# A change to a kernel

A Trainium2 kernel in Tile. Each change is traced through the code before it is run; then its result is given, and at the end why.

## The inputs

From the reference program:

~~~python
D_MODEL = 1024
BATCH = 1
SEQ = 512
DEPTH = 1
HEAD_DIM = 64
NSA_HEADS = D_MODEL // 2 // HEAD_DIM
NSA_KV_GROUPS = 2
CMP_BLOCK = 32
CMP_STRIDE = 16
CMP_HIDDEN = 256
SEL_BLOCK = 64
SEL_TOPN = 16
NSA_WINDOW = 512
SWA_HEADS = D_MODEL // 2 // HEAD_DIM
SWA_KV_HEADS = 2
SWA_WINDOW = 128
REL_BUCKETS = 32
REL_MAX_DIST = 128
MEM_LEN = 256
XATTN_HEADS = 4
XATTN_HEAD_DIM = D_MODEL // XATTN_HEADS
D_FF = ((8 * D_MODEL // 3 + 127) // 128) * 128
NSA_WIDTH = NSA_HEADS * HEAD_DIM
NSA_KV_WIDTH = NSA_KV_GROUPS * HEAD_DIM
SWA_WIDTH = SWA_HEADS * HEAD_DIM
SWA_KV_WIDTH = SWA_KV_HEADS * HEAD_DIM
IN_WIDTH = NSA_WIDTH + 6 * NSA_KV_WIDTH + 3 * NSA_HEADS + SWA_WIDTH + 2 * SWA_KV_WIDTH + 2 * D_MODEL
Q_BLOCK = 128
EPS = 1e-6
NEG_INF = -1e30
FORCE = 1e4
kernel_name = 'hybrid_nsa_swa_sink_macaron_layer'
~~~

The reference program's inputs, by name, type and shape:

~~~text
x: float32 [1, 512, 1024]
mem: float32 [1, 256, 1024]
norm_ffn1: float32 [1, 1024]
w1_gate: float32 [1, 1024, 2816]
w1_up: float32 [1, 1024, 2816]
w1_down: float32 [1, 2816, 1024]
norm_mix: float32 [1, 1024]
w_in: float32 [1, 1024, 4120]
cmp_pe_k: float32 [1, 32, 64]
cmp_w1_k: float32 [1, 2048, 256]
cmp_w2_k: float32 [1, 256, 64]
cmp_pe_v: float32 [1, 32, 64]
cmp_w1_v: float32 [1, 2048, 256]
cmp_w2_v: float32 [1, 256, 64]
attn_sinks: float32 [1, 8]
rel_bias: float32 [32, 16]
w_up_a: float32 [1, 512, 1024]
w_up_b: float32 [1, 512, 1024]
w_out: float32 [1, 1024, 1024]
norm_xattn: float32 [1, 1024]
norm_mem: float32 [1, 1024]
w_xq: float32 [1, 1024, 1024]
w_xkv: float32 [1, 1024, 2048]
w_xo: float32 [1, 1024, 1024]
norm_ffn2: float32 [1, 1024]
w2_gate: float32 [1, 1024, 2816]
w2_up: float32 [1, 1024, 2816]
w2_down: float32 [1, 2816, 1024]
norm_final: float32 [1024]
~~~

## The kernel

This version passes the check below. Parts that the changes do not touch are left out, as marked.

~~~python
import math
from contextlib import ExitStack
import numpy as np
import concourse.bass as bass
import concourse.tile as tile
from concourse import mybir
from concourse._compat import with_exitstack
F32 = mybir.dt.float32
F32R = mybir.dt.float32r
AF = mybir.ActivationFunctionType
ALU = mybir.AluOpType
AX = mybir.AxisListType
PSUM = bass.MemoryType.PSUM
P = 128
D = 1024
S = 512
KT = D // P
NT = S // P
FF = 2816
FT = FF // P
MEM = 256
MT = MEM // P
NCMP = 31
EPS = 1e-6
NEG = -1e30
BIG = 3.0e38
SA = 912
FA = 1040
FB = 384
VC = 408
DOWN = (8, 8, 6)
OFF = (0, 128, 384, 768)
NB = 30
AHEAD = 40
LB = 3
PB = 3
STEP = 512
SCALE_V = (128, 512)
QA = 4
QB0 = 14
QB = 2
UP0 = 2
UPD = 2
WA = 27
SLOT_A = "STSffTSfPSTSfPTffPfP"
SLOT_B = "fSSfTTSfffPP"
GRP = ((0,), (1,), (2, 3))
@with_exitstack
def hybrid_layer(ctx: ExitStack, tc: tile.TileContext, a: dict):
    nc = tc.nc
    V, A, T = nc.vector, nc.scalar, nc.tensor
    g = ctx.enter_context(tc.tile_pool(name="g", bufs=1))
    ps = ctx.enter_context(tc.tile_pool(name="ps", bufs=1, space=PSUM))
    def bank(tag):
        n = {"d": 3, "s": 2, "t": 2, "o": 1}[tag]
        return ps.tile([P, 512], F32, tag=tag, name=f"ps_{tag}", bufs=n)
    def f32(ap):
        return ap.bitcast(F32)
    def big(dt, name):
        return g.tile([P, S], dt, tag="B", name=name, bufs=NB)
    def raw_tile():
        return g.tile([P, 1024], F32, tag="wr", name="wr", bufs=3)
    def split(h, l, src):
        A.activation(h, src, AF.Copy)
        V.tensor_sub(l, src, f32(h))
    def wpair():
        return (g.tile([P, 1024], F32R, tag="wh", name="wh", bufs=2),
                g.tile([P, 1024], F32R, tag="wl", name="wl", bufs=2))
    def wload(src, cols=1024):
        raw = raw_tile()
        nc.sync.dma_start(raw[:, :cols], src)
        h, l = wpair()
        with tc.high_priority(offset=AHEAD):
            for c in range(0, cols, STEP):
                e = min(cols, c + STEP)
                split(h[:, c:e], l[:, c:e], raw[:, c:e])
        return h, l
    def dense_steps(out, chunks, mh, ml, first=None):
        total = 3 * sum(n for _, n in chunks)
        i = k = 0
        for src, n in chunks:
            h, l = first or wload(src, n * P)
            for kk in range(n):
                c = slice(kk * P, (kk + 1) * P)
                for w, m in ((h, mh[k]), (h, ml[k]), (l, mh[k])):
                    yield T.matmul(out, w[:, c], m, start=i == 0, stop=i == total - 1)
                    i += 1
                k += 1
    def dense(*args):
        for _ in dense_steps(*args):
            pass
    x = [big(F32, f"x{k}") for k in range(KT)]
    def load_x(k):
        nc.sync.dma_start(x[k], a["x"][k * P:(k + 1) * P, :])
    raw0 = [raw_tile(), raw_tile()]
    src0 = [a["w1_gate"][0], a["w1_up"][0]]
    gains = g.tile([P, 6 * KT], F32, name="gains")
    nc.scalar.dma_start(gains, a["gains"])
    def load_w(i, c0, c1):
        nc.sync.dma_start(raw0[i][:, c0:c1], src0[i][:, c0:c1])
    load_w(0, 0, 256)
    load_x(0)
    load_w(1, 0, 256)
    load_x(1)
    load_w(0, 256, 1024)
    load_x(2)
    load_w(1, 256, 1024)
    for k in range(3, KT):
        load_x(k)
    ident = g.tile([P, P], F32, name="ident")
    nc.gpsimd.dma_start(ident, a["ident"])
    ones = g.tile([P, 1], F32, name="ones")
    V.memset(ones, 1.0)
    xh = [g.tile([P, S], F32R, name=f"xh{k}") for k in range(KT)]
    xl = [g.tile([P, S], F32R, name=f"xl{k}") for k in range(KT)]
    class Norm:
        def __init__(self, width, tag, nsq=1, tsq=None, tacc=None):
            self.tsq = tsq or ("sq" + tag, nsq)
            self.tacc = tacc or ("acc" + tag, 1)
            self.w = width
            self.n = width // P
            self.tag = tag
            self.acc = None
        def feed(self, pool, src):
            sq = pool.tile([P, self.w], F32, tag=self.tsq[0], name="sq", bufs=self.tsq[1])
            A.activation(sq[:, :self.w], src, AF.Square)
            if self.acc is None:
                self.acc = pool.tile([P, self.w], F32, tag=self.tacc[0], name="acc", bufs=self.tacc[1])
                V.tensor_copy(self.acc[:, :self.w], sq[:, :self.w])
            else:
                V.tensor_add(self.acc[:, :self.w], self.acc[:, :self.w], sq[:, :self.w])
        def sums(self):
            st = bank("t")
            for j in range(self.n):
                T.matmul(st[:, j:j + 1], self.acc[:, j * P:(j + 1) * P], ones, start=True, stop=True)
            return st
        def sums2(self, more, c0):
            st = bank("t")
            n = more.shape[1] // P
            for i, (src, o) in enumerate(((self.acc, c0), (more, 0))):
                for j in range(n):
                    T.matmul(st[:, j:j + 1], src[:, o + j * P:o + (j + 1) * P], ones,
                             start=i + j == 0, stop=i == 1, skip_group_check=True)
            return st
        def rstd(self, st, n):
            v = g.tile([P, NT], F32, tag="nv", name="nv", bufs=2)[:, :n]
            r = g.tile([P, NT], F32, tag="nr" + self.tag, name="nr", bufs=2)[:, :n]
            e = g.tile([P, NT], F32, tag="ne", name="ne", bufs=2)[:, :n]
            V.tensor_scalar(v, st[:, :n], 1.0 / D, EPS, op0=ALU.mult, op1=ALU.add)
            A.activation(e, v, AF.Sqrt)
            V.reciprocal(r, e)
            V.tensor_mul(e, r, v)
            V.scalar_tensor_tensor(e, e, -0.5, r, op0=ALU.mult, op1=ALU.mult)
            V.scalar_tensor_tensor(r, e, 1.5, r, op0=ALU.add, op1=ALU.mult)
            return r
        def finish(self):
            n = self.n
            r = self.rstd(self.sums(), n)
            bc = bank("t")
            for j in range(n):
                T.matmul(bc[:, j * P:(j + 1) * P], r[:, j:j + 1].to_broadcast([P, P]), ident,
                         start=True, stop=True)
            rb = g.tile([P, S], F32, tag="rb" + self.tag, name="rb", bufs=1)[:, :self.w]
            A.activation(rb, bc[:, :self.w], AF.Copy)
            self.r, self.rb = r, rb
            return self
    def gain(i, k):
        return gains[:, i * KT + k:i * KT + k + 1]
    def scale_split(h, l, src, gcol):
        A.activation(h, src, AF.Copy, scale=gcol)
        V.scalar_tensor_tensor(l, src, gcol, f32(h), op0=ALU.mult, op1=ALU.subtract)
    def ffn(pool, tag, rb, nrm, gi, first=None, hook=None, done=None):
        def act(n):
            return pool.tile([P, S], F32R, tag="act", name=n, bufs=2 * FT - (NB - KT))
        ah, al = [], []
        for f in range(FT):
            mk = act if 2 * f >= NB - KT else (lambda n: big(F32R, n))
            ah.append(mk("ah"))
            al.append(mk("al"))
            pg, pu = bank("d"), bank("d")
            fg, fu = first if first and f == 0 else (None, None)
            dense(pg, [(a[f"w{tag}_gate"][f], KT)], xh, xl, fg)
            t1 = pool.tile([P, S], F32, tag="t1", name="t1", bufs=2)
            V.tensor_mul(t1, pg, rb())
            s1 = pool.tile([P, S], F32, tag="s1", name="s1", bufs=2)
            A.activation(s1, t1, AF.Silu)
            V.tensor_mul(s1, s1, rb())
            dense(pu, [(a[f"w{tag}_up"][f], KT)], xh, xl, fu)
            ac = pool.tile([P, S], F32, tag="ac", name="ac", bufs=2)
            V.tensor_mul(ac, pu, s1)
            split(ah[f], al[f], ac)
            if hook:
                hook(f)
        for m in range(KT):
            pd = bank("d")
            src = a[f"w{tag}_down"][m]
            ch, o = [], 0
            for n in DOWN:
                ch.append((src[:, o * P:(o + n) * P], n))
                o += n
            if done and m == KT - 1:
                for c0 in (0, S // 2):
                    c = slice(c0, c0 + S // 2)
                    dense(pd[:, :S // 2], ch, [t[:, c] for t in ah], [t[:, c] for t in al])
                    V.scalar_tensor_tensor(x[m][:, c], pd[:, :S // 2], 0.5, x[m][:, c], op0=ALU.mult, op1=ALU.add)
                    done(m, c0)
                    pd = bank("d") if c0 == 0 else None
                continue
            dense(pd, ch, ah, al)
            V.scalar_tensor_tensor(x[m], pd, 0.5, x[m], op0=ALU.mult, op1=ALU.add)
            if done:
                done(m)
                continue
            scale_split(xh[m], xl[m], x[m], gain(gi, m))
            nrm.feed(pool, x[m])
    fa_d = tc.dram_tile([8, FA], F32, name="fa_d")
    fb_d = tc.dram_tile([8, FB], F32, name="fb_d")
    fa_r = tc.dram_tile([8, P, FA], F32, name="fa_r")
    fb_r = tc.dram_tile([8, P, FB], F32, name="fb_r")
    x_d = tc.dram_tile([KT, P, S], F32, name="x_d")
    with tc.tile_pool(name="f1", bufs=1, reuse_waits="tile") as pool:
        first = [wpair(), wpair()]
        def part(i, c0, c1):
            h, l = first[i]
            split(h[:, c0:c1], l[:, c0:c1], raw0[i][:, c0:c1])
        part(0, 0, 256)
        for k in range(KT):
            scale_split(xh[k], xl[k], x[k], gain(0, k))
            if k < 3:
                part(*((1, 0, 256), (0, 256, 1024), (1, 256, 1024))[k])
        n1 = Norm(S, "x", 3)
        for k in range(KT):
            n1.feed(pool, x[k])
        n1.finish()
        tb = {}
        def tables(f):
            if f == 0:
                tb["rel"] = pool.tile([33, 16], F32, name="rel")
                tb["oh32"] = pool.tile([P, FA + FB], F32, name="oh32")
                nc.gpsimd.dma_start(tb["rel"], a["rel"])
                nc.gpsimd.dma_start(tb["oh32"], a["oh"])
            if f != 5:
                return
            rel, oh32 = tb["rel"], tb["oh32"]
            rr = pool.tile([P, 16], F32R, name="rr")
            oh = pool.tile([P, FA + FB], F32R, name="oh")
            V.memset(rr.bitcast(F32), 0.0)
            A.activation(rr[:33], rel, AF.Copy)
            V.tensor_sub(rr[64:97], rel, f32(rr[:33]))
            A.activation(oh, oh32, AF.Copy)
            fa = pool.tile([8, FA], F32, name="fa")
            fb = pool.tile([8, FB], F32, name="fb")
            for dst, c0, w, hs in ((fa, 0, FA, slice(0, 8)), (fb, FA, FB, slice(8, 16))):
                for c in range(0, w, 512):
                    n = min(512, w - c)
                    b = bank("t")
                    T.matmul(b[:8, :n], rr[:, hs], oh[:, c0 + c:c0 + c + n], start=True, stop=True)
                    V.tensor_copy(dst[:, c:c + n], b[:8, :n])
            nc.gpsimd.dma_start(fa_d, fa)
            nc.gpsimd.dma_start(fb_d, fb)
            nc.gpsimd.dma_start(fa_r, fa_d.unsqueeze(1).to_broadcast([8, P, FA]))
            nc.gpsimd.dma_start(fb_r, fb_d.unsqueeze(1).to_broadcast([8, P, FB]))
        n2 = Norm(S, "x", 3)
        ffn(pool, "1", lambda: n1.rb, n2, 1, first, tables)
        for k in range(KT):
            nc.gpsimd.dma_start(x_d[k], x[k])
        n2.finish()
    rb, rs = n2.rb, n2.r
    n3 = Norm(S, "x", tsq=("q32", 1), tacc=("osw", 1))
    with tc.tile_pool(name="mix", bufs=1, reuse_waits="tile") as mp:
        def tmp(tag, n=1, dt=F32):
            return mp.tile([P, S], dt, tag=tag, name=tag, bufs=n)
        def small(name, w=4, n=3):
            return mp.tile([P, w], F32, tag="sm" + name, name=name, bufs=n)
        def ltile():
            return mp.tile([P, 1280], F32, tag="L", name="L", bufs=LB)
        def win(i):
            return [(a["w_in"][i], KT)]
        sinks = mp.tile([P, 8], F32, name="sinks")
        nc.gpsimd.dma_start(sinks, a["sinks"].to_broadcast([P, 8]))
        nsink = mp.tile([P, 8], F32, name="nsink")
        V.tensor_scalar(nsink, sinks, -1.0, None, op0=ALU.mult)
        rowm = mp.tile([P, 1], F32, name="rowm")
        nc.gpsimd.dma_start(rowm, a["rowm"])
        hr = mp.tile([P, NT], F32, name="hr")
        V.tensor_scalar(hr, rs, 0.5, None, op0=ALU.mult)
        cst = ltile()
        pe, w2k, w2v, zero = cst[:, :64], cst[:, 64:320], cst[:, 320:448], cst[:, 448:576]
        nc.gpsimd.dma_start(pe, a["pe"])
        nc.gpsimd.dma_start(w2k, a["w2k"])
        nc.gpsimd.dma_start(w2v, a["w2v"])
        V.memset(zero, 0.0)
        vcs = [[mp.tile([P, P], F32R, name=f"vcs{gg}{i}") for i in range(2)] for gg in range(2)]
        fh = [big(F32R, "fh").rearrange("p (j c) -> p j c", c=P) for _ in range(4)]
        fl = [big(F32R, "fl").rearrange("p (j c) -> p j c", c=P) for _ in range(4)]
        def compress_in(kind):
            pj = bank("d")
            dense(pj, win(kind), xh, xl)
            c32 = tmp("q32")
            V.tensor_mul(c32, pj, rb)
            cv = c32.rearrange("p (n s) -> p n s", s=16)
            for b in range(2):
                f = big(F32, "F")
                nc.gpsimd.memset(f, 0.0)
                f = f.rearrange("p (j g n) -> p j g n", g=2, n=32)
                for par in range(2):
                    for gg in range(2):
                        src = cv[gg * 64:(gg + 1) * 64, b:b + NCMP, par::2].rearrange("p n j -> p j n")
                        pv = pe[gg * 64:(gg + 1) * 64, kind * 32 + (par != gg) * 16 + b * 8:][:, :8]
                        V.tensor_add(f[par * 64:(par + 1) * 64, :, gg, :NCMP], src,
                                     pv.unsqueeze(2).to_broadcast([64, 8, NCMP]))
                f = f.rearrange("p j g n -> p j (g n)")
                for c in range(2):
                    o = slice(kind * 64, kind * 64 + 64)
                    split(fh[2 * b + c][:, :, o], fl[2 * b + c][:, :, o], f[:, 4 * c:4 * c + 4, :])
        def compress_mlp(between):
            ph = bank("s")
            for c in range(8):
                h, l = wload(a["cw1"][c])
                for jl in range(2):
                    jp = 2 * c + jl
                    mh, ml = fh[jp // 4][:, jp % 4, :], fl[jp // 4][:, jp % 4, :]
                    wc = slice(jl * 512, jl * 512 + 512)
                    for z, (w, m) in enumerate(((h, mh), (h, ml), (l, mh))):
                        T.matmul(ph, m, w[:, wc], start=jp == 0 and z == 0, stop=jp == 15 and z == 2)
                if c in between:
                    between[c]()
# ... lines 328 to 331 left out
            V.tensor_mul(u, hx, hx)
            V.tensor_scalar(u, u, 0.044715, 1.0, op0=ALU.mult, op1=ALU.add)
            V.tensor_mul(u, u, hx)
            A.activation(u, u, AF.Tanh, scale=math.sqrt(2.0 / math.pi))
            V.scalar_tensor_tensor(hx, u, 1.0, hx, op0=ALU.add, op1=ALU.mult)
            V.tensor_scalar(hx, hx, 0.5, None, op0=ALU.mult)
            b = bank("t")
# ... lines 339 to 360 left out
        def wide(n):
            return mp.tile([P, 544], F32R, tag="kks", name=n, bufs=4)
        def keys(i, mk=None, c0=0):
            pj = bank("d")
            dense(pj, win(i), xh, xl)
# ... lines 366 to 396 left out
        gsig = mp.tile([P, 24, NT], F32, name="gsig")
        vst = [mp.tile([P, 6, 2, 64], F32R, name=f"vst{i}") for i in range(NT)]
# ... lines 399 to 404 left out
        V.tensor_scalar(gsig, gsig, 0.5, 0.5, op0=ALU.mult, op1=ALU.add)
# ... lines 406 to 420 left out
        def spread(pt, n):
            h = tmp("pth", PB, F32R)
            l = tmp("ptl", PB, F32R)
            A.activation(h[:, :n], pt[:, :n], AF.Copy)
            V.tensor_sub(l[:, :n], pt[:, :n], f32(h[:, :n]))
            return h, l
        def gather(po, o32, gg):
            own = slice(gg * 64, gg * 64 + 64)
            oth = slice(64 - gg * 64, 128 - gg * 64)
            t = tmp("osw")
            A.activation(t[own], po[oth], AF.Copy)
            V.tensor_add(o32[own], po[own], t[own])
        def pvmm(po, cols, w, h, l, src, start=False):
            T.matmul(po[:, cols], w, h[:, src], start=start, stop=False, skip_group_check=True)
            T.matmul(po[:, cols], w, l[:, src], start=False, stop=False, skip_group_check=True)
        def score(out, q, i, kk, ks):
            tk = slice(i * P, (i + 1) * P)
            first = T.matmul(out, q[:, tk], kk[0][:, ks], start=True, stop=False)
            T.matmul(out, q[:, tk], kk[1][:, ks], start=False, stop=True)
            return first
        def scale_rows(sl, r):
            if sl.shape[1] in SCALE_V:
                V.tensor_scalar(sl, sl, r, None, op0=ALU.mult)
            else:
                A.activation(sl, sl, AF.Copy, scale=r)
        def head_a(h, q):
            gg = h // 4
            hd = {}
            def start(br):
                if br:
                    hd["strip"] = mp.tile([P, SA], F32, tag="strA", name="strA", bufs=2)
                    fap = fa_r[h, 0, 127:127 + SA]
                    nc.gpsimd.dma_start(hd["strip"], bass.AP(fap.tensor, fap.offset, [[FA - 1, P], [1, SA]]))
                else:
                    hd["lc"] = mp.tile([P, NT, 32], F32, tag="lc", name="lc", bufs=2)
                hd[br] = ltile(), small("ms"), small("ss")
            def cadd(i, src):
                c = 31 + (3 - i) * P
                V.tensor_add(hd["lc"][:, i, :], src, hd["strip"][:, c:c + 497:16])
# ... lines 460 to 479 left out
            def norm(br):
                L, ms, ss = hd[br]
                r = small("r")
                V.reciprocal(r, ss)
                V.tensor_mul(r, r, gsig[:, (br + 1) * 8 + h, :])
                for i in (0, 1, 2, 3):
                    scale_rows(L[:, OFF[i]:OFF[i] + (i + 1) * P], r[:, i:i + 1])
            def cmp_norm():
# ... lines 488 to 499 left out
                c2 = hd["c2"] = mp.tile([P, 256], F32R, tag="c2", name="c2", bufs=1)
                cz = c2.rearrange("p (a z i) -> p a z i", a=2, z=2)
                split(cz[:, :, 0, :], cz[:, :, 1, :], lc.rearrange("p (a i) n -> p a (i n)", a=2))
            def turn(br, g):
                if br and g == 0:
                    hd["po"] = bank("o")
                pt = bank("t")
                if g == 3:
                    for pr in range(2):
                        T.transpose(pt[:, pr * P:(pr + 1) * P], f32(hd["c2"][:, pr * P:(pr + 1) * P]), ident)
                    ph = tmp("pth", PB, F32R)
                    A.activation(ph[:, :256], pt[:, :256], AF.Copy)
                    hd["pt", br, g] = ph, None
                    return
                L = hd[br][0]
                c = 0
                for s in GRP[g]:
                    for i in range(s, NT):
                        T.transpose(pt[:, c:c + P], L[:, OFF[i] + s * P:OFF[i] + (s + 1) * P], ident)
                        c += P
                hd["pt", br, g] = spread(pt, c)
# ... lines 521 to 535 left out
            def unit(br):
                ss = [lambda: (start(br), rows(br, 3))] + [lambda i=i: rows(br, i) for i in (2, 1, 0)]
                ss.append(lambda: (norm(br), None if br else cmp_norm()))
                n = 3 if br else 4
                return (ss, [lambda g=g: turn(br, g) for g in range(n)],
                        [lambda g=g: values(br, g) for g in range(n)],
                        None if br else lambda o32: gather(hd["po"], o32, gg))
            return [unit(1), unit(0)]
        def head_b(h, q):
            gg = h // 4
            hd = {}
            def part(i):
                return hd["L"][:, i * 256 + (P if i == 0 else 0):(i + 1) * 256]
            def start():
                hd["strip"] = mp.tile([P, 256], F32, tag="strB", name="strB", bufs=2)
                fap = fb_r[h, 0, 127:127 + 256]
                nc.gpsimd.dma_start(hd["strip"], bass.AP(fap.tensor, fap.offset, [[FB - 1, P], [1, 256]]))
                hd["L"], hd["ms"], hd["ss"] = ltile(), small("ms"), small("ss")
            def rows(pr):
                sp = bank("s")
                two = []
                for i in (2 * pr, 2 * pr + 1):
                    c = (i % 2) * 256
                    lo = P if i == 0 else 0
                    o = sp[:, c + lo:c + 256]
                    score(o, q, i, kkb[gg], slice(max(i - 1, 0) * P, (i + 1) * P))
                    two.append((i, lo, o))
                for i, lo, o in two:
                    V.tensor_tensor_reduce(part(i), o, hd["strip"][:, lo:], -1.0, BIG, ALU.add, ALU.min,
                                           hd["ms"][:, i:i + 1])
# ... lines 566 to 579 left out
            def turn(g):
                if g == 0:
                    hd["po"] = bank("o")
                pt = bank("t")
                c = 0
                for s in grps[g]:
                    for i in range(s, min(s + 2, NT)):
                        o = i * 256 + (P if i == s else 0)
                        T.transpose(pt[:, c:c + P], hd["L"][:, o:o + P], ident)
                        c += P
                hd["pt", g] = spread(pt, c)
            def values(g):
                ph, pl = hd["pt", g]
                c = 0
                for s in grps[g]:
                    n = min(256, S - s * P)
                    pvmm(hd["po"], slice(s * P, s * P + n), vst[s][:, 4 + gg].rearrange("p z d -> p (z d)"),
                         ph, pl, slice(c, c + n), start=s == 0)
                    c += n
# ... lines 599 to 602 left out
        def gate(ab, m):
            pj = bank("d")
            yield from dense_steps(pj, win((13, 21)[ab] + m), xh, xl)
            t = big(F32, "gate")
            V.tensor_mul(t, pj, rb)
            A.activation(t, t, AF.Tanh, scale=0.5)
            gt[ab, m] = t
        def up(which, m0, oh, ol, then):
            h, l = wload(a[which][m0 // 2])
            for mm in range(2):
                pj = bank("d")
                n = 0
                for k in range(4):
                    c = slice((mm * 4 + k) * P, (mm * 4 + k + 1) * P)
                    for w, m in ((h, oh[k]), (h, ol[k]), (l, oh[k])):
                        yield T.matmul(pj, w[:, c], m, start=n == 0, stop=n == 11)
                        n += 1
                then(m0 + mm, pj)
        def up_a(m, pj):
            V.scalar_tensor_tensor(gt[0, m], gt[0, m], 1.0, pj, op0=ALU.add, op1=ALU.mult)
        oah, oal, obh, obl = [], [], [], []
        def run(steps):
            for _ in steps:
                pass
# ... lines 627 to 633 left out
        def pull(n):
            end = made["n"] + n
            while made["n"] < end and rest:
                mm = next(rest[0], None)
                if mm is None:
                    rest.pop(0)
                    continue
                made["n"] += 1
                made["last"] = mm
# ... lines 643 to 649 left out
        def unit(u):
            j, z, h, k = units[u]
            if (j, z) not in heads:
                while 5 + j not in qs:
                    pull(1)
                heads[j, z] = (head_a if j < 4 else head_b)(h, qs[5 + j][z])
            return heads[j, z][k]
# ... lines 657 to 693 left out
        def up_b(m, pj):
            t = tmp("zg", 2)
            V.scalar_tensor_tensor(t, gt[1, m], 1.0, pj, op0=ALU.add, op1=ALU.mult)
            V.tensor_add(t, t, gt[0, m])
            mh[m], ml[m] = big(F32R, "mh"), big(F32R, "ml")
            split(mh[m], ml[m], t)
# ... lines 700 to 727 left out
    with tc.tile_pool(name="xa", bufs=1, reuse_waits="tile") as xp:
        def halves(n):
            out = []
            for k in range(0, KT, 2):
                t = big(F32R, n)
                out += [t[:, :MEM], t[:, MEM:]]
            return out
        def tmp(tag, n=1, dt=F32):
            return xp.tile([P, S], dt, tag=tag, name=tag, bufs=n)
# ... lines 737 to 745 left out
        for f in range(2):
            pj = [bank("d") for _ in range(MT)]
            for c in range(4):
                h, l = wload(a["w_xv"][f, c])
                for kk in range(2):
                    k = 2 * c + kk
                    w = slice(kk * 512, kk * 512 + 512)
                    for t in range(MT):
                        tk = slice(t * P, (t + 1) * P)
                        for z, (m, ww) in enumerate(((gh, h), (gh, l), (gl, h))):
                            T.matmul(pj[t], m[k][:, tk], ww[:, w], start=k == 0 and z == 0,
                                     stop=k == KT - 1 and z == 2)
            for t in range(MT):
                v32 = tmp("tmp", 3)
                V.tensor_scalar(v32, pj[t], nm.r[:, t:t + 1], None, op0=ALU.mult)
                split(vh[t][f], vl[t][f], v32)
        oh = [(big(F32R, "oh") if k < 4 else tmp("o", 8, F32R)) for k in range(KT)]
        ol = [(big(F32R, "ol") if k < 4 else tmp("o", 8, F32R)) for k in range(KT)]
        def xq(hd):
            out = []
            for dt in range(2):
                pj = bank("d")
                dense(pj, [(a["w_xq"][2 * hd + dt], KT)], xh, xl)
                q32 = tmp("tmp", 3)
                V.scalar_tensor_tensor(q32, pj, 1.0 / 16, n3.rb, op0=ALU.mult, op1=ALU.mult)
                h = tmp("xqh", 4, F32R)
                l = tmp("xql", 4, F32R)
                split(h, l, q32)
                out.append((h, l))
            return out
        def xscores(hd, q):
            L = xp.tile([P, NT, MEM], F32, tag="xL", name="xL", bufs=2)
            ss = xp.tile([P, NT], F32, tag="xs", name="xs", bufs=2)
            mx = xp.tile([P, NT], F32, tag="xm", name="xm", bufs=2)
            for i in range(NT):
                sp = bank("s")[:, :MEM]
                tk = slice(i * P, (i + 1) * P)
                n = 0
                for dt in range(2):
                    k = 2 * hd + dt
                    for m, w in ((q[dt][0], kh[k]), (q[dt][0], kl[k]), (q[dt][1], kh[k])):
                        T.matmul(sp, m[:, tk], w, start=n == 0, stop=n == 5)
                        n += 1
                V.tensor_reduce(mx[:, i:i + 1], sp, axis=AX.X, op=ALU.max, negate=True)
                A.activation(L[:, i, :], sp, AF.Exp, bias=mx[:, i:i + 1], accum_out=ss[:, i:i + 1])
            r = xp.tile([P, NT], F32, tag="xr", name="xr", bufs=2)
            V.reciprocal(r, ss)
            for i in range(NT):
                V.tensor_scalar(L[:, i, :], L[:, i, :], r[:, i:i + 1], None, op0=ALU.mult)
            return L
        def xvalues(hd, L):
            pts = []
            for t in range(MT):
# ... lines 799 to 802 left out
                l = tmp("xpl", 4, F32R)
                split(h, l, pt)
                pts.append((h, l))
            for dt in range(2):
                po = bank("o")
                n = 0
                c = slice((hd % 2) * 256 + dt * P, (hd % 2) * 256 + (dt + 1) * P)
                for t in range(MT):
                    for w, m in ((vh, pts[t][0]), (vh, pts[t][1]), (vl, pts[t][0])):
                        T.matmul(po, w[t][hd // 2][:, c], m, start=n == 0, stop=n == 5)
                        n += 1
                split(oh[2 * hd + dt], ol[2 * hd + dt], po)
        qn = xq(0)
        for hd in range(4):
            q = qn
            if hd < 3:
                qn = xq(hd + 1)
            xvalues(hd, xscores(hd, q))
        n4 = Norm(S, "x")
        for m in range(KT):
            pj = bank("d")
            dense(pj, [(a["w_xo"][m], KT)], oh, ol)
            V.tensor_add(x[m], pj, x[m])
            scale_split(xh[m], xl[m], x[m], gain(3, m))
            n4.feed(xp, x[m])
        n4.finish()
    n5 = Norm(S, "x", 3)
    with tc.tile_pool(name="f2", bufs=1, reuse_waits="tile") as pool:
        gx = []
        halves = [[], []]
        def turn(half, i, ks):
            if len(halves[half]) <= i:
                halves[half].append(bank(("ssot", "ddds")[half][i]))
            for k in ks:
                c = (k - 4 * half) * P
                T.transpose(halves[half][i][:, c:c + P], gx[k][:, i * P:(i + 1) * P], ident)
        def finish(c0):
            c = slice(c0, c0 + S // 2)
            tiles = range(c0 // P, c0 // P + 2)
            m = KT - 1
            sq = pool.tile([P, S // 2], F32, tag="sqx", name="sq", bufs=3)
            A.activation(sq, x[m][:, c], AF.Square)
            V.tensor_scalar(gx[m][:, c], x[m][:, c], gain(4, m), None, op0=ALU.mult)
            for i in tiles:
                turn(1, i, range(4, m))
            st = n5.sums2(sq, c0)
            for i in tiles:
                turn(1, i, (m,))
            r = n5.rstd(st, 2)
            for i in tiles:
                o = pool.tile([P, D], F32, tag="out", name="out", bufs=2)
                rr = r[:, i % 2:i % 2 + 1]
                A.activation(o[:, :512], halves[0][i], AF.Copy, scale=rr)
                V.tensor_scalar(o[:, 512:], halves[1][i], rr, None, op0=ALU.mult)
                if c0:
                    nc.scalar.dma_start(a["out"][i * P:(i + 1) * P, :512], o[:, :512])
                    nc.sync.dma_start(a["out"][i * P:(i + 1) * P, 512:], o[:, 512:])
                else:
                    (nc.sync if i % 2 else nc.scalar).dma_start(a["out"][i * P:(i + 1) * P, :], o)
        def done(m, c0=0):
            if c0 == 0:
                gx.append(pool.tile([P, S], F32, tag=("t1", "t1", "s1", "s1", "ac", "ac", "t1", "t1")[m],
                                    name="gx", bufs=2))
            if m == KT - 1:
                finish(c0)
                return
            A.activation(gx[m], x[m], AF.Copy, scale=gain(4, m))
            n5.feed(pool, x[m])
            if m == 3:
                for i in range(NT):
                    turn(0, i, range(4))
        ffn(pool, "2", lambda: n4.rb, n5, None, done=done)
OUT = (S, D)
def _tiles(w):
    kk, n = w.shape
    return np.ascontiguousarray(
        w.reshape(kk // P, P, n // P, P).transpose(2, 1, 0, 3).reshape(n // P, P, kk))
def _buckets():
    d = np.arange(S)
    dm = np.maximum(d, 1).astype(np.float32)
    large = 16 + (np.log(dm / np.float32(16)) / np.float32(math.log(128 / 16)) * np.float32(16)).astype(np.int32)
    large = np.minimum(large, 31)
    return np.where(d < 16, d, large)
def _onehot(width, top, limit):
    bk = _buckets()
    oh = np.zeros((33, width), np.float32)
    for c in range(width):
        d = top - c
        oh[bk[d] if 0 <= d < limit else 32, c] = 1.0
    return oh
def _layout(inp):
    f = {k: np.asarray(v) for k, v in inp.items()}
    out = {}
    out["x"] = f["x"][0].T
# ... lines 897 to 899 left out
    for t in "12":
        out[f"w{t}_gate"] = _tiles(f[f"w{t}_gate"][0])
        out[f"w{t}_up"] = _tiles(f[f"w{t}_up"][0])
        out[f"w{t}_down"] = _tiles(f[f"w{t}_down"][0])
    w = f["w_in"][0]
    def pair(c0):
        return np.concatenate(
            [w[:, c0 + hd * 64:c0 + hd * 64 + 64] for j in range(4) for hd in (j, 4 + j)], axis=1)
    cols = [w[:, 512:640], w[:, 640:768], w[:, 768:896], w[:, 1024:1152], w[:, 1816:1944],
            pair(0), pair(1304), w[:, 2072:3096], w[:, 3096:4120]]
# ... lines 910 to 913 left out
    for n in "kv":
        p = f[f"cmp_pe_{n}"][0].reshape(16, 2, 64)
        pes.append(p.transpose(1, 2, 0).reshape(P, 16))
        pes.append(p[:, ::-1].transpose(1, 2, 0).reshape(P, 16))
    out["pe"] = np.concatenate(pes, axis=1)
    w1 = np.concatenate([f[f"cmp_w1_{n}"][0].reshape(8, 2, P, 256) for n in "kv"], axis=3)
# ... lines 920 to 923 left out
    out["sinks"] = f["attn_sinks"].reshape(1, 8)
    out["rel"] = np.concatenate([f["rel_bias"], np.full((1, 16), NEG, np.float32)], axis=0)
    for n, s in (("wua", "w_up_a"), ("wub", "w_up_b")):
        r = f[s][0].reshape(2, 4, 64, D).transpose(1, 0, 2, 3).reshape(S, D)
# ... lines 928 to 935 left out
    out["ident"] = np.eye(P, dtype=np.float32)
    oh = np.concatenate([_onehot(FA, 511, S), _onehot(FB, 255, 128)], axis=1)
    gap = np.zeros((31, FA + FB), np.float32)
    out["oh"] = np.concatenate([oh, gap, oh, gap], axis=0)
    out["rowm"] = (np.arange(P) >= 31).astype(np.float32).reshape(P, 1)
    return {k: np.ascontiguousarray(v) for k, v in out.items()}
def kernel(**inputs):
    import concourse.bacc as _bacc
    import concourse.tile as _tile
    from concourse.bass_utils import run_bass_kernel_spmd as _run
    nc = _bacc.Bacc("TRN2", target_bir_lowering=False, num_devices=1)
    arrays, aps = {}, {}
    for name, v in _layout(inputs).items():
        arrays[f"in_{name}_dram"] = v
        aps[name] = nc.dram_tensor(f"in_{name}_dram", v.shape, F32, kind="ExternalInput").ap()
    aps["out"] = nc.dram_tensor("out_0_dram", OUT, F32, kind="ExternalOutput").ap()
# ... lines 952 to 956 left out
~~~

## The check

Each version is built for the chip and then run in the instruction-level simulator with its race detector on. The run must end, and the outputs must be finite and agree with the reference within bounds. A version can fail by a data race, a semaphore race, a deadlock, NaN or inf, wrong values, a read of memory that it has not written, or a refusal by the build. The simulator fills memory that was never written with NaN and refuses most reads of bytes that still belong to an earlier tile. Tile gives a tile its slot at its first write; tiles of one tag take their slots in the order in which the code first writes them, while other ready work may be reordered; a deadlock over slots is found when the kernel is built. The race detector takes semaphore waits and drains, with what follows from them, as order. Queue order serves between TensorE's matmuls and transposes, except in the row-tile case below; on another engine it does not order a compute instruction's write after an earlier compute instruction's read, whatever the distance. It also counts as data races, when nothing orders them, two engines on one PSUM bank and 32-partition quadrant, reads included; two matmuls from different row tiles of one tiling mode into one bank and quadrant; and two Pool instructions in which different Q7 cores both read or both write the same 16 partitions, the cores being counted from each operand's start partition. A wait on an engine's compute instruction covers its earlier compute instructions. Most reads of SBUF or PSUM bytes last written under another tensor's name are refused, padding included.

## Change 1, to the kernel above

~~~diff
--- before.py
+++ after.py
@@ -30,7 +30,10 @@
 VC = 408
 DOWN = (8, 8, 6)
 OFF = (0, 128, 384, 768)
-NB = 30
+NB = 46
+NE = 23
+NSTD = 4
+NEARLY = 4
 AHEAD = 40
 LB = 3
 PB = 3
@@ -44,6 +47,7 @@
 WA = 27
 SLOT_A = "STSffTSfPSTSfPTffPfP"
 SLOT_B = "fSSfTTSfffPP"
+TB = ((0, 512), (512, 512), (1024, 400))
 GRP = ((0,), (1,), (2, 3))
 @with_exitstack
 def hybrid_layer(ctx: ExitStack, tc: tile.TileContext, a: dict):
@@ -111,8 +115,8 @@
     nc.gpsimd.dma_start(ident, a["ident"])
     ones = g.tile([P, 1], F32, name="ones")
     V.memset(ones, 1.0)
-    xh = [g.tile([P, S], F32R, name=f"xh{k}") for k in range(KT)]
-    xl = [g.tile([P, S], F32R, name=f"xl{k}") for k in range(KT)]
+    xh = [big(F32R, f"xh{k}") for k in range(KT)]
+    xl = [big(F32R, f"xl{k}") for k in range(KT)]
     class Norm:
         def __init__(self, width, tag, nsq=1, tsq=None, tacc=None):
             self.tsq = tsq or ("sq" + tag, nsq)
@@ -169,50 +173,232 @@
     def scale_split(h, l, src, gcol):
         A.activation(h, src, AF.Copy, scale=gcol)
         V.scalar_tensor_tensor(l, src, gcol, f32(h), op0=ALU.mult, op1=ALU.subtract)
-    def ffn(pool, tag, rb, nrm, gi, first=None, hook=None, done=None):
-        def act(n):
-            return pool.tile([P, S], F32R, tag="act", name=n, bufs=2 * FT - (NB - KT))
-        ah, al = [], []
-        for f in range(FT):
-            mk = act if 2 * f >= NB - KT else (lambda n: big(F32R, n))
-            ah.append(mk("ah"))
-            al.append(mk("al"))
+    def ffn(pool, tag, nrm_in, gin, nrm, gi, first=None, hook=None, done=None):
+        def ext(name, dt=F32):
+            return pool.tile([P, S], dt, tag="E", name=name, bufs=NE)
+        wsrc = {"g": a[f"w{tag}_gate"], "u": a[f"w{tag}_up"]}
+        act, ah, al = [None] * FT, [None] * FT, [None] * FT
+        def act_split(f):
+            ah[f], al[f] = (big(F32R, n) if f < 19 else ext(n, F32R) for n in ("ah", "al"))
+            split(ah[f], al[f], act[f])
+        blk = {n: [None, None] for n in ("b11", "b21", "b22", "n1", "t3", "n2", "t4")}
+        def halves(t):
+            return t.rearrange("p (j c) -> p j c", j=2)
+        def prepare(i):
+            ys = []
+            for k0 in (2 * i, 2 * i + 4):
+                y = pool.tile([P, 1024], F32, tag="S", name="y", bufs=3)
+                for j in range(2):
+                    V.scalar_tensor_tensor(y[:, j * S:(j + 1) * S], x[k0 + j], gain(gin, k0 + j), nrm_in.rb,
+                                           op0=ALU.mult, op1=ALU.mult)
+                ys.append(halves(y))
+            yt, yb = ys
+            ta, tb_, ba, bb = yt[:, :, :256], yt[:, :, 256:], yb[:, :, :256], yb[:, :, 256:]
+            sums = {n: big(F32, n + "s") for n in ("n1", "t3", "n2", "t4")}
+            v = {n: halves(t) for n, t in sums.items()}
+            V.tensor_sub(v["n1"], ta, tb_)
+            V.tensor_sub(v["t3"], bb, tb_)
+            V.scalar_tensor_tensor(v["n2"], v["n1"], -1.0, bb, op0=ALU.mult, op1=ALU.subtract)
+            V.scalar_tensor_tensor(v["t4"], v["n2"], -1.0, ba, op0=ALU.mult, op1=ALU.subtract)
+            for n, src in (("b11", ta), ("b21", ba), ("b22", bb)):
+                h, l = big(F32R, n), big(F32R, n)
+                A.activation(halves(h), src, AF.Copy)
+                V.tensor_sub(halves(l), src, halves(f32(h)))
+                blk[n][i] = h, l
+            for n in ("t3", "t4", "n2", "n1"):
+                h, l = ext(n, F32R), ext(n, F32R)
+                split(h, l, sums[n])
+                blk[n][i] = h, l
+        for f in range(NSTD):
             pg, pu = bank("d"), bank("d")
             fg, fu = first if first and f == 0 else (None, None)
-            dense(pg, [(a[f"w{tag}_gate"][f], KT)], xh, xl, fg)
-            t1 = pool.tile([P, S], F32, tag="t1", name="t1", bufs=2)
-            V.tensor_mul(t1, pg, rb())
-            s1 = pool.tile([P, S], F32, tag="s1", name="s1", bufs=2)
+            dense(pg, [(wsrc["g"][f], KT)], xh, xl, fg)
+            t1 = ext("t1")
+            V.tensor_mul(t1, pg, nrm_in.rb)
+            s1 = ext("s1")
             A.activation(s1, t1, AF.Silu)
-            V.tensor_mul(s1, s1, rb())
-            dense(pu, [(a[f"w{tag}_up"][f], KT)], xh, xl, fu)
-            ac = pool.tile([P, S], F32, tag="ac", name="ac", bufs=2)
-            V.tensor_mul(ac, pu, s1)
-            split(ah[f], al[f], ac)
+            V.tensor_mul(s1, s1, nrm_in.rb)
+            dense(pu, [(wsrc["u"][f], KT)], xh, xl, fu)
+            act[f] = big(F32, "act")
+            V.tensor_mul(act[f], pu, s1)
             if hook:
                 hook(f)
-        for m in range(KT):
-            pd = bank("d")
-            src = a[f"w{tag}_down"][m]
+            if f in (0, 1):
+                prepare(f)
+        pairs = [(w, f) for f in range(NSTD, FT, 2) for w in "gu"]
+        NQ = len(pairs)
+        q_ = [dict() for _ in range(NQ)]
+        def load(q):
+            w, f = pairs[q]
+            d = q_[q]
+            w = wsrc[w]
+            d["r1"] = raw_tile()
+            nc.sync.dma_start(d["r1"], w[f])
+            d["s"] = pool.tile([P, 1024], F32, tag="S", name="s31", bufs=3)
+            s31 = halves(d["s"])
+            o = w[f + 1]
+            nc.sync.dma_start(s31, bass.AP(o.tensor, o.offset, [[1024, P], [0, 2], [1, 512]]))
+            o = w[f]
+            nc.gpsimd.dma_start(s31, bass.AP(o.tensor, o.offset, [[1024, P], [P * 1024 + 512, 2], [1, 512]]),
+                                accum_op=ALU.add)
+        def load2(q):
+            w, f = pairs[q]
+            q_[q]["r2"] = pool.tile([P, 1024], F32, tag="R2", name="r2", bufs=1)
+            nc.sync.dma_start(q_[q]["r2"][:, 512:], wsrc[w][f + 1][:, 512:])
+        def hl(tag_, n):
+            return tuple(pool.tile([P, n], F32R, tag=tag_ + z, name=tag_ + z, bufs=1) for z in "hl")
+        def s2(q):
+            d = q_[q]
+            d["s2"] = ext("s2")
+            V.tensor_add(d["s2"], d["s"][:, 512:], d["r1"][:, :512])
+        def s4(q):
+            d = q_[q]
+            V.tensor_add(d["r2"][:, :512], d["s2"], d["r1"][:, 512:])
+        def h1(q):
+            d = q_[q]
+            d["h1"] = wpair()
+            split(*d["h1"], d["r1"])
+        def h2(q):
+            d = q_[q]
+            h, l = d["h2"] = hl("h2", 1024)
+            split(h[:, :512], l[:, :512], d["s"][:, :512])
+            split(h[:, 512:], l[:, 512:], d["s2"])
+        def h3(q):
+            d = q_[q]
+            d["h3"] = hl("h3", 512)
+            split(*d["h3"], d["s"][:, 512:])
+        def h4(q):
+            d = q_[q]
+            d["h4"] = hl("h4", 1024)
+            split(*d["h4"], d["r2"])
+        def product(out, w, c0, n, start=False):
+            i = 0
+            for k in range(4):
+                c = slice(c0 + k * P, c0 + (k + 1) * P)
+                bh, bl = (t[:, k % 2 * 256:k % 2 * 256 + 256] for t in blk[n][k // 2])
+                for ww, m in ((w[0], bh), (w[0], bl), (w[1], bh)):
+                    T.matmul(out, ww[:, c], m, start=start and i == 0, stop=i == 11, skip_group_check=True)
+                    i += 1
+        def join_b(q):
+            d = q_[q]
+            d["c2"] = ext("c2")
+            V.tensor_add(d["c2"][:, 256:], d["g"][:, 256:], d["p7"])
+        def join_a(q):
+            d = q_[q]
+            V.tensor_add(d["c2"][:, :256], d["x"], d["p7"])
+            w, f = pairs[q]
+            if w == "g":
+                d["sg1"] = ext("sg")
+                A.activation(d["sg1"], d["c2"], AF.Silu, scale=-1.0)
+            else:
+                act[f + 1] = big(F32, "act")
+                V.scalar_tensor_tensor(act[f + 1], d["c2"], -1.0, q_[q - 1]["sg1"],
+                                       op0=ALU.mult, op1=ALU.mult)
+        def out_g(q):
+            d = q_[q]
+            w, f = pairs[q]
+            if w == "g":
+                d["sg0"] = ext("sg")
+                A.activation(d["sg0"], d["g"], AF.Silu)
+            else:
+                act[f] = big(F32, "act")
+                V.tensor_mul(act[f], d["g"], q_[q - 1]["sg0"])
+        load(0)
+        load(1)
+        load2(0)
+        for _ in range(2):
+            t = bank("s")
+            T.matmul(t, xh[0][:, :P], xl[0], start=True, stop=True, skip_group_check=True)
+        s2(0)
+        h1(0)
+        h2(0)
+        early = list(range(NEARLY))
+        for q in range(NQ + 1):
+            d = q_[q] if q < NQ else None
+            e = q_[q - 1] if q else None
+            if d:
+                x_, g_ = bank("d")[:, :256], bank("s")
+                d["x"], d["g"] = x_, g_
+                product(x_, d["h1"], 0, "b11", True)
+                A.activation(g_[:, :256], x_, AF.Copy)
+                h3(q)
+                if q + 2 < NQ:
+                    load(q + 2)
+                if q + 1 < NQ:
+                    s2(q + 1)
+                p7 = bank("o")[:, :256]
+                product(p7, d["h2"], 0, "t3", True)
+                t = ext("p7")[:, :256]
+                A.activation(t, p7, AF.Copy)
+                d["p7"] = t
+                if q + 1 < NQ:
+                    h1(q + 1)
+            if e:
+                join_b(q - 1)
+                product(e["x"], e["h4"], 512, "t4")
+                join_a(q - 1)
+            if d:
+                s4(q)
+                product(x_, d["h2"], 512, "n2")
+                A.activation(g_[:, 256:], x_, AF.Copy)
+                if q + 1 < NQ:
+                    h2(q + 1)
+                product(g_[:, :256], d["h1"], 512, "b21")
+            if e:
+                product(e["g"][:, 256:], e["h4"], 0, "b22")
+                out_g(q - 1)
+            if d:
+                h4(q)
+                if q + 1 < NQ:
+                    load2(q + 1)
+                if early:
+                    act_split(early.pop(0))
+                product(g_[:, 256:], d["h3"], 0, "n1")
+        def chunks(m):
             ch, o = [], 0
             for n in DOWN:
-                ch.append((src[:, o * P:(o + n) * P], n))
+                ch.append((a[f"w{tag}_down"][m][:, o * P:(o + n) * P], n))
                 o += n
+            return ch
+        def finish_m(m, pd):
+            V.scalar_tensor_tensor(x[m], pd, 0.5, x[m], op0=ALU.mult, op1=ALU.add)
+            if done:
+                done(m)
+            else:
+                nrm.feed(pool, x[m])
+        two = [bank("d"), bank("d")]
+        o = 0
+        for c, n in enumerate(DOWN):
+            ws = [wload(*(lambda z: (z[0], z[1] * P))(chunks(m)[c])) for m in range(2)]
+            for f in range(o, o + n):
+                if ah[f] is None:
+                    act_split(f)
+            for m in range(2):
+                h, l = ws[m]
+                for kk in range(n):
+                    cc = slice(kk * P, (kk + 1) * P)
+                    f = o + kk
+                    for z, (w, v) in enumerate(((h, ah[f]), (h, al[f]), (l, ah[f]))):
+                        T.matmul(two[m], w[:, cc], v, start=f == 0 and z == 0, stop=f == FT - 1 and z == 2)
+            o += n
+        for m in range(2):
+            finish_m(m, two[m])
+        for m in range(2, KT):
+            pd = bank("d")
             if done and m == KT - 1:
                 for c0 in (0, S // 2):
                     c = slice(c0, c0 + S // 2)
-                    dense(pd[:, :S // 2], ch, [t[:, c] for t in ah], [t[:, c] for t in al])
+                    dense(pd[:, :S // 2], chunks(m), [t[:, c] for t in ah], [t[:, c] for t in al])
                     V.scalar_tensor_tensor(x[m][:, c], pd[:, :S // 2], 0.5, x[m][:, c], op0=ALU.mult, op1=ALU.add)
                     done(m, c0)
                     pd = bank("d") if c0 == 0 else None
                 continue
-            dense(pd, ch, ah, al)
-            V.scalar_tensor_tensor(x[m], pd, 0.5, x[m], op0=ALU.mult, op1=ALU.add)
-            if done:
-                done(m)
-                continue
-            scale_split(xh[m], xl[m], x[m], gain(gi, m))
-            nrm.feed(pool, x[m])
+            dense(pd, chunks(m), ah, al)
+            finish_m(m, pd)
+        if not done:
+            for m in range(KT):
+                xh[m], xl[m] = big(F32R, f"xh{m}"), big(F32R, f"xl{m}")
+                scale_split(xh[m], xl[m], x[m], gain(gi, m))
     fa_d = tc.dram_tile([8, FA], F32, name="fa_d")
     fb_d = tc.dram_tile([8, FB], F32, name="fb_d")
     fa_r = tc.dram_tile([8, P, FA], F32, name="fa_r")
@@ -228,7 +414,7 @@
             scale_split(xh[k], xl[k], x[k], gain(0, k))
             if k < 3:
                 part(*((1, 0, 256), (0, 256, 1024), (1, 256, 1024))[k])
-        n1 = Norm(S, "x", 3)
+        n1 = Norm(S, "x", tsq=("E", NE), tacc=("E", NE))
         for k in range(KT):
             n1.feed(pool, x[k])
         n1.finish()
@@ -236,32 +422,33 @@
         def tables(f):
             if f == 0:
                 tb["rel"] = pool.tile([33, 16], F32, name="rel")
-                tb["oh32"] = pool.tile([P, FA + FB], F32, name="oh32")
                 nc.gpsimd.dma_start(tb["rel"], a["rel"])
-                nc.gpsimd.dma_start(tb["oh32"], a["oh"])
-            if f != 5:
+                for i, (c0, n) in enumerate(TB):
+                    tb[i] = big(F32, "oh32")
+                    nc.gpsimd.dma_start(tb[i][:, :n], a["oh"][:, c0:c0 + n])
+            if f != 1:
                 return
-            rel, oh32 = tb["rel"], tb["oh32"]
+            rel = tb["rel"]
             rr = pool.tile([P, 16], F32R, name="rr")
-            oh = pool.tile([P, FA + FB], F32R, name="oh")
             V.memset(rr.bitcast(F32), 0.0)
             A.activation(rr[:33], rel, AF.Copy)
             V.tensor_sub(rr[64:97], rel, f32(rr[:33]))
-            A.activation(oh, oh32, AF.Copy)
-            fa = pool.tile([8, FA], F32, name="fa")
-            fb = pool.tile([8, FB], F32, name="fb")
-            for dst, c0, w, hs in ((fa, 0, FA, slice(0, 8)), (fb, FA, FB, slice(8, 16))):
-                for c in range(0, w, 512):
-                    n = min(512, w - c)
+            for i, (c0, n) in enumerate(TB):
+                oh = big(F32R, "oh")
+                A.activation(oh[:, :n], tb[i][:, :n], AF.Copy)
+                for lo, hi, hs, dst, base in ((0, FA, slice(0, 8), fa_d, 0), (FA, FA + FB, slice(8, 16), fb_d, FA)):
+                    e0, e1 = max(c0, lo), min(c0 + n, hi)
+                    if e0 >= e1:
+                        continue
                     b = bank("t")
-                    T.matmul(b[:8, :n], rr[:, hs], oh[:, c0 + c:c0 + c + n], start=True, stop=True)
-                    V.tensor_copy(dst[:, c:c + n], b[:8, :n])
-            nc.gpsimd.dma_start(fa_d, fa)
-            nc.gpsimd.dma_start(fb_d, fb)
+                    T.matmul(b[:8, :e1 - e0], rr[:, hs], oh[:, e0 - c0:e1 - c0], start=True, stop=True)
+                    t = big(F32, "fab")
+                    V.tensor_copy(t[:8, :e1 - e0], b[:8, :e1 - e0])
+                    nc.gpsimd.dma_start(dst[:, e0 - base:e1 - base], t[:8, :e1 - e0])
             nc.gpsimd.dma_start(fa_r, fa_d.unsqueeze(1).to_broadcast([8, P, FA]))
             nc.gpsimd.dma_start(fb_r, fb_d.unsqueeze(1).to_broadcast([8, P, FB]))
-        n2 = Norm(S, "x", 3)
-        ffn(pool, "1", lambda: n1.rb, n2, 1, first, tables)
+        n2 = Norm(S, "x", tsq=("E", NE), tacc=("E", NE))
+        ffn(pool, "1", n1, 0, n2, 1, first, tables)
         for k in range(KT):
             nc.gpsimd.dma_start(x_d[k], x[k])
         n2.finish()
@@ -826,7 +1013,7 @@
             scale_split(xh[m], xl[m], x[m], gain(3, m))
             n4.feed(xp, x[m])
         n4.finish()
-    n5 = Norm(S, "x", 3)
+    n5 = Norm(S, "x", tsq=("E", NE), tacc=("E", NE))
     with tc.tile_pool(name="f2", bufs=1, reuse_waits="tile") as pool:
         gx = []
         halves = [[], []]
@@ -840,7 +1027,7 @@
             c = slice(c0, c0 + S // 2)
             tiles = range(c0 // P, c0 // P + 2)
             m = KT - 1
-            sq = pool.tile([P, S // 2], F32, tag="sqx", name="sq", bufs=3)
+            sq = pool.tile([P, S], F32, tag="E", name="sq", bufs=NE)[:, :S // 2]
             A.activation(sq, x[m][:, c], AF.Square)
             V.tensor_scalar(gx[m][:, c], x[m][:, c], gain(4, m), None, op0=ALU.mult)
             for i in tiles:
@@ -850,7 +1037,7 @@
                 turn(1, i, (m,))
             r = n5.rstd(st, 2)
             for i in tiles:
-                o = pool.tile([P, D], F32, tag="out", name="out", bufs=2)
+                o = pool.tile([P, D], F32, tag="S", name="out", bufs=3)
                 rr = r[:, i % 2:i % 2 + 1]
                 A.activation(o[:, :512], halves[0][i], AF.Copy, scale=rr)
                 V.tensor_scalar(o[:, 512:], halves[1][i], rr, None, op0=ALU.mult)
@@ -861,8 +1048,7 @@
                     (nc.sync if i % 2 else nc.scalar).dma_start(a["out"][i * P:(i + 1) * P, :], o)
         def done(m, c0=0):
             if c0 == 0:
-                gx.append(pool.tile([P, S], F32, tag=("t1", "t1", "s1", "s1", "ac", "ac", "t1", "t1")[m],
-                                    name="gx", bufs=2))
+                gx.append(pool.tile([P, S], F32, tag="E", name="gx", bufs=NE))
             if m == KT - 1:
                 finish(c0)
                 return
@@ -871,7 +1057,7 @@
             if m == 3:
                 for i in range(NT):
                     turn(0, i, range(4))
-        ffn(pool, "2", lambda: n4.rb, n5, None, done=done)
+        ffn(pool, "2", n4, 3, n5, None, done=done)
 OUT = (S, D)
 def _tiles(w):
     kk, n = w.shape
~~~

### Trace

1. The diff, hunk by hunk.
- Constants: `NB` 30 to 46; new `NE=23`, `NSTD=4`, `NEARLY=4`, `TB`.
- `xh`/`xl`: 16 tiles move from their own slots to tag `B`.
- `ffn`: four plain f-blocks, then 18 products of a Winograd-like scheme. Tags `B`, `E` (23), `S` (3), `R2` (1), `h2`/`h3`/`h4` high and low (1 each), `wr`, `wh`, `wl`; banks `d`, `s`, `o`. Activations wait as `act` in `B` and are split by `act_split`; the first two down columns run together; new `xh`/`xl` follow when `done` is absent.
- `n1`, `n2`, `n5`: square and accumulator go to tag `E`.
- `tables`: three `B` tiles for `oh32`, three for `oh`, four for `fab`.
- `f2`: `sq` and `gx` in `E`, `out` in `S`; `ffn` gets norm objects.

2. Does SBUF still fit? In `g`: `B` 46·2048 = 94208, `wr` 12288, `wh` and `wl` 16384, `gains` 192, `ident` 512, `rbx` 2048, sum 125632; `ones` and the norm columns add about 288 with padding. In `f1`: `E` 47104, `S` 12288, `R2` 4096, `h2` 8192, `h3` 4096, `h4` 8192, `rel` and `rr` 128, sum 84096. Together about 210016. Left-out lines may put a second `rb` tile in `g`, 2048 more, giving about 212000. The Trainium skill gives about 208 KiB usable per partition, 212992. It fits narrowly. `g` itself does not grow: 30+16 equals 46.

3. Tables. `TB` covers 0..512, 512..1024, 1024..1424. The last splits at `FA`=1040 into 16 and 384 columns, so there are four matmuls. Only `t[:8, :e1 - e0]` is written and read. The DRAM pieces join to 1040 and 384, and `fa_r` is read from `fa_d` under Tile's tracked dependencies. Closed.

4. Load arithmetic. `s31` is first written from `w[f + 1]` columns 0..511 twice (`[0, 2]`), then `accum_op=ALU.add` from the gpsimd queue adds `w[f]` columns 512.. and `w[f+1]` columns 512... Accumulation belongs to GpSimd DMAs, and this one waits for the plain write as a tracked access of the same tile. No destination element repeats; the zero step is on a source. Legal.

5. Accumulation on a ScalarE-written PSUM region: `A.activation(g_[:, :256], x_, AF.Copy)` and then `product(g_[:, :256], d["h1"], 512, "b21")` with no start. Are the written-bits set? The Trainium skill says engine writes neither set nor clear them, and a matmul sets the bits of its columns. Two warm matmuls `T.matmul(t, xh[0][:, :P], xl[0], start=True...)` each cover 512 columns in one of the two `s` slots. Inside the loop every matmul to an `s` bank has start False, so the bits stay set. `x_` begins with start True and keeps its bits for `n2` and `t4`. Closed by the warm matmuls.

6. Slots of `E` in the loop. `prepare` leaves `t3`, `t4`, `n2`, `n1`, high and low, for two values of i: 16. On top come `s2`, `c2`, `p7`, `sg0`, `sg1` with overlap of neighbouring q, about 7. 23 is tight, but at the final q nothing new is opened, and the 16 are released after their last products. No certain failure is shown here.

7. Slots of `B`, early part. At start: `x` 8 and `xh`/`xl` 16, total 24. After f=0: `act[0]`, three `oh32`, four sums and six `b11`/`b21`/`b22` tiles, 38. After f=3, with sums and tables released: 24 + 12 + 4 = 40. The warm matmuls are the last reads of `xh`/`xl`, so 16 slots return: 24.

8. `B` through the loop. `NQ` is 18 (f = 4, 6, ..., 20, for g and u). Each u product adds one `act` in `join_a` and one in `out_g`. `early` splits f = 0..3 at q = 0..3: each takes `ah` and `al` and then frees its `act`, net one. At the last trip: `x` 8, blocks 12, split pairs 8, `act[4..21]` 18, total 46. That equals `NB`, so the last activations still fit.

9. `B` in the down part. After the last products the 12 blocks are released, leaving 34: `x` 8, pairs of f = 0..3 8, acts 18. The loop `for f in range(o, o + n)` calls `act_split(f)` in rising f. Each runs
`ah[f], al[f] = (big(F32R, n) if f < 19 else ext(n, F32R) ...)` and `split(ah[f], al[f], act[f])`, so for f<19 two `B` slots are taken before one is given back. After f=4: 35. After f=14: 45. For f=15, `ah[15]` makes 46 and `al[15]` finds no slot, because `act[15..21]` are all still held.

10. Can the order of ready work relieve that? `act_split(19)` to `act_split(21)` write tag `E` and need only finished acts. `E` has free slots, since the 16 block tiles are done, and a different tag may run ahead. If they run first, three acts leave `B`: 42 after f=14, then f=15 peaks at 44 and ends at 43, f=16 at 44, f=17 at 45.

11. f=18, even in that best case. Held: `x` 8, pairs of f = 0..17 36, `act[18]` 1, total 45. `A.activation(h, src, AF.Copy)` gives `ah[18]` slot 46. `V.tensor_sub(l, src, f32(h))` needs a 47th for `al[18]`. Who could release one?
- `act[18]` is read by this same `tensor_sub`, so its release follows the instruction that is waiting.
- The pairs of f = 0..17 are read by every down column up to `m = KT - 1`, and those columns also need `al[18]`.
- The `x` tiles are read and written in `finish_m`, after `stop=f == FT - 1`, and in the first layer later by `scale_split` and the `x_d` stores.
- No other `B` tile is live: sums, blocks, tables and the old `xh`/`xl` are past their last access.

The new `xh`/`xl` tiles are first written later still. The wait is therefore circular on every schedule. The finished state, 8 + 2·19 = 46, matches `NB` exactly, but the step into it needs one temporary slot more.

12. Could `x` be elsewhere in the first layer? `x = [big(F32, f"x{k}") for k in range(KT)]` puts it in `B`, and no later line before the down part replaces it. Left-out lines lie in the later attention parts and in `_layout`, so they do not bear on this count.

13. Remaining places. `gx`, `sq` and `out` in `f2` have tags with enough slots: at that point `E` holds six pair tiles, `acc`, eight `gx` and a few squares, under 23. The second call of `ffn` uses the same `act_split` boundary, but the first is met before it. Sign check of the joins: `act[f + 1]` is built from `c2` with -1 on both the Silu scale and the product, which agrees with negated sums.

14. Weighing. Space passes narrowly, the PSUM accumulation closes by the warm matmuls, and the accumulating DMA is legal. The certain fault is tag `B`: 45 slots held plus two wanted against 46, with `act[18]` unable to leave before `al[18]` is written. It is a cycle over slots, to be found when the kernel is built. The forecast is a deadlock.

Verdict before the run: it deadlocks (chance of passing: 6 in 100).

### Result

The version deadlocked.

~~~text
DeadlockException: Deadlock detected!
Tile al_3080 (needed by I-3082, InstTensorTensor from kernel.py::69) is waiting for a slot of tag 'B' of pool 'g' (bufs=46); all of that tag's slots are held by act_2719, ah_1090, ah_2895, ah_2899, ah_2903, ah_2907, ah_2975, ah_2979, ah_2983, ah_2987, ah_2991, ah_2995, ah_2999, ah_3003, ah_3071, ah_3075, ah_3079, ah_700, ah_830, ah_960, al_1091, al_2896, al_2900, al_2904, al_2908, al_2976, al_2980, al_2984, al_2988, al_2992, al_2996, al_3000, al_3004, al_3072, al_3076, al_701, al_831, al_961, x0_61, x1_62, x2_63, x3_64, x4_65, x5_66, x6_67, x7_68.
Tile wh_3143 (needed by I-3145, InstActivation from kernel.py::68) is waiting for a slot of tag 'wh' (without tag= or offset=, a tile's tag is its name) of pool 'g' (bufs=2); all of that tag's slots are held by wh_3057, wh_3065.
Tile wr_3236 (needed by I-3237, InstDMACopy from kernel.py::75) is waiting for a slot of tag 'wr' (without tag= or offset=, a tile's tag is its name) of pool 'g' (bufs=3); all of that tag's slots are held by wr_3141, wr_3173, wr_3205.
If the tiles on a line above must be live at the same time, raise bufs= for their tag or give some of them another tag.
  line 1138, in kernel: with _tile.TileContext(nc) as tc:
~~~

## Trying a fix

Step 11 found this fault. The message's al_3080 is `al[18]`, the 47th `B` tile: the 46 holders are eight `x` tiles, 19 `ah`, 18 `al` and act_2719, which is `act[18]`. The `wh` and `wr` lines are loads queued behind the stalled down columns.

~~~diff
--- before.py
+++ after.py
@@ -180,5 +180,5 @@
         act, ah, al = [None] * FT, [None] * FT, [None] * FT
         def act_split(f):
-            ah[f], al[f] = (big(F32R, n) if f < 19 else ext(n, F32R) for n in ("ah", "al"))
+            ah[f], al[f] = (big(F32R, n) if f < 18 else ext(n, F32R) for n in ("ah", "al"))
             split(ah[f], al[f], act[f])
         blk = {n: [None, None] for n in ("b11", "b21", "b22", "n1", "t3", "n2", "t4")}
~~~

With f = 18 to 21 split into `E`, four acts can leave `B`; f = 17 then peaks at 45 and ends at 44. `E` carries eight pair tiles instead of six; in `f2`, with eight `gx`, an accumulator and a few squares, it stays under 23. Space does not change. Later code that the deadlock hid remains a risk: whether the warm matmuls reach both `s` slots, values, and races around the attention parts. Chance of passing: 70 in 100.

The patched version passed the check.

The pass confirms that moving the pair of f = 18 to `E` is enough. The patch, not run on a chip, cures the fault for the check. It gives up one pair's place in `B`. The forecast's 45 for f = 17 holds only if the `E` splits run ahead; in code order f = 15 still wants 47, so a lower boundary would be sturdier.

## Why change 1 failed

The deciding rule comes from the check's text and the message: a tile gets its slot at its first write and holds it until its last use is done. A split therefore needs its source and both results live together.

Before the change the source was `ac`, in a tag of the pool and never in `B`, and each pair was split at once. A split took two slots of its results' tag and had to free none.

On a chip. The build stops while the instructions are being ordered, so no program exists and nothing reaches a chip.

The trace in hindsight. The forecast was right, by the right cause. Step 11 decided it. The message also confirms step 10's best case: one act remains, so f = 19 to 21 had left `B`. The patched version relies on the same running ahead: for the peak at f = 17 to fit in 46, at least three of the splits of f = 18 to 21 must come first.

Step 9 is false in "`al[15]` finds no slot": by the order of the names `ah_3003` and `al_3004` are f = 15, and both are held; step 10 corrects it.
Step 4 is false in "adds `w[f]` columns 512..": the source starts at `w[f]` column 0, so it adds columns 0 to 511.
Step 6 is false in "at the final q nothing new is opened": `join_b(17)` opens `c2` in `E` at q = 18.
Step 7's "the last reads of `xh`/`xl`" is exact only for `xh[0]` and `xl[0]`: the other 14 tiles are last read by the products of f = 3, and the return of 16 slots stands.
Step 8 is false in "blocks 12" and the total of 46: `act[20]` and `act[21]` are written at q = 18, where only `t4` and `b22` are still read, so the eight `b11` and `b21` tiles are past their last reads; that the activations fit stands.
Step 12 is false in where the left-out lines lie: lines 952 to 956 are in `kernel`; its count stands.

Step 2's second `rb` rests on a guess.

To carry over. When a change splits a tile into two tiles of its own tag, count the slots with source and both results live together, at the last split as well as in the finished state. Allow for other-tag work running ahead before naming the trip that stalls.
